# A change to a kernel

A Trainium2 kernel in raw Bass. Each change is traced through the code before it is run; then its result is given, and at the end why.

## The inputs

From the reference program:

~~~python
D_MODEL = 1024
BATCH = 1
SEQ = 256
DEPTH = 2
RET_HEADS = 4
RET_DK = 64
RET_DV = 128
RET_CHUNK = 128
RET_THETA = 10000.0
DSA_HEADS = 8
DSA_KV_HEADS = 2
DSA_DH = 64
DSA_ROT = DSA_DH // 4
ROPE_THETA = 500000.0
IDX_HEADS = 4
IDX_DH = 64
IDX_ROT = IDX_DH // 4
TOPK_MAX = 256
Q_BLOCK = 128
GLA_HEADS = 4
GLA_DK = 64
GLA_DV = 128
GLA_RANK = 16
GLA_TAU = 16.0
GLA_CHUNK = 64
N_BRANCH = 3
RMS_EPS = 1e-6
RET_W = RET_HEADS * RET_DV
DSA_W = DSA_HEADS * DSA_DH
GLA_W = GLA_HEADS * GLA_DV
IN_WIDTH = sum(w for _, w in IN_SPLITS)
CTX_LEN = 256
GRID_W = 64
ROPE_BASE = 10000.0
NORM_EPS = 1e-6
NEG_INF = -1e30
A_HEADS = 8
A_KV_HEADS = 2
A_HEAD_DIM = 64
A_WIDTH = A_HEADS * A_HEAD_DIM
A_KV_WIDTH = A_KV_HEADS * A_HEAD_DIM
WINDOW = 128
A_BLOCK = 128
B_GROUPS = 8
B_WIDTH = D_MODEL // 2
B_GROUP_DIM = B_WIDTH // B_GROUPS
CHUNK = 128
EVEN_MIX = A_WIDTH + B_WIDTH
EVEN_IN = A_WIDTH + 2 * A_KV_WIDTH + 2 * B_WIDTH + EVEN_MIX
C_HEADS = 16
C_NOPE = 64
C_ROPE = 32
C_V = 64
def setup_inputs(seed=0):
    out = dict(first_inputs(seed))
    for name, value in second_inputs(seed + 1).items():
        if name != "x":
            out[name + "_2"] = value
    return out
def setup_inputs(seed=0):
    import zlib
    import numpy as np
    out = dict(_drawn_inputs(seed))
    spreads = {}
    factors = {'pre_norm': 5.281,
     'post_norm': 8.0,
     'gla_w_lr': 8.0,
     'gla_b_lr': 8.0,
     'w_br_dsa': 3.219,
     'ctx_2': 3.865,
     'norm_g_2': 4.465,
     'b_ada_2': 4.242,
     'sink0_2': 8.0,
     'gm_ln_g_2': 8.0,
     'gm_ln_b_2': 8.0,
     'gm_bs_2': 8.0,
     'q_norm_2': 8.0,
     'w_qb_2': 2.836,
     'kv_norm_2': 8.0}
    for name, (base, spread) in spreads.items():
        noise = np.random.default_rng([zlib.crc32(name.encode()), seed]).standard_normal(out[name].shape)
        drawn = base * np.exp(spread * noise) if base else spread * noise
        out[name] = __import__('jax').numpy.asarray(drawn.astype(out[name].dtype))
    for name, factor in factors.items():
        out[name] = (out[name] * factor).astype(out[name].dtype)
    return out
~~~

## The kernel

This version passes the check below. Parts that the changes do not touch are left out, as marked.

~~~python
from contextlib import ExitStack
import numpy as np
import concourse.bass as bass
from concourse import mybir
from concourse.alu_op_type import AluOpType as ALU
F32 = mybir.dt.float32
F32R = mybir.dt.float32r
I32 = mybir.dt.int32
U8 = mybir.dt.uint8
ACT = mybir.ActivationFunctionType
AX = mybir.AxisListType.X
P = 128
D = 1024
KD = D // P
S = 256
TT = S // P
CT = 256 // P
DEPTH = 2
# ... lines 19 to 22 left out
RING = 3
SLOT = 4096
# ... lines 25 to 33 left out
MERGES = 6
# ... lines 35 to 42 left out
SLOT1 = {_n: _s for _n, _, _s in RING1}
SPLIT_FROM = (2, 1)
SHIFTS = 4
# ... lines 46 to 52 left out
NT = TT + CT
# ... lines 54 to 62 left out
E_WIDE = ("e_g0", "e_g1", "e_o0", "e_o1")
E_ROWS_AT = {11: 0, 12: 1}
# ... lines 65 to 68 left out
BUFFERS, PIECE = 4, 512
# ... lines 70 to 76 left out
MLA_HEADS, MLA_QK, MLA_NOPE, MLA_V = 16, 96, 64, 64
# ... lines 78 to 80 left out
HALVES = [1, 2, 4, 8, 16, 32, 64]
# ... lines 82 to 84 left out
PARTS = [0, 4, 0, 2, 4, 6]
# ... lines 86 to 91 left out
N_COLS = 249
CONDS, GROUP, PICK = 3, 32, 16
# ... lines 94 to 98 left out
    def __init__(self, units, before=None):
# ... lines 100 to 111 left out
def units_of_layer1(l):
# ... lines 113 to 131 left out
    proj = ["ret_g0", "ret_g1", "dsa_g0", "dsa_g1", "gla_g0", "gla_g1"]
    for m in range(MERGES):
        proj += [f"merge{m}0", f"merge{m}1"]
    for g, name in enumerate(proj):
        u.append((name, g % 2 + {"merge4": 6, "merge5": 2}.get(name[0:6], 0)))
        if g < len(gap):
            u += gap[g]
        if name.startswith("merge") and name.endswith("1"):
# ... lines 140 to 146 stand in the diff
        for t in range(TT):
# ... lines 148 to 157 stand in the diff
def units_of_layer_e():
    n = [0, 0]
    def turn():
        n[0] += 1
        return 2 + (n[0] - 1) % 6
    def proj():
        n[1] += 1
        return (n[1] - 1) % 2
# ... lines 166 to 198 left out
def units_of_layer_o():
    n = [4, 0]
    def turn():
        n[0] += 1
        return 2 + (n[0] - 1) % 6
    def proj():
        n[1] += 1
        return (n[1] - 1) % 2
# ... lines 207 to 233 stand in the diff
            return ctx.enter_context(nc.semaphore(name))
        def pool_of(stack):
            return lambda name, shape, dt=F32: stack.enter_context(nc.sbuf_tensor(name, shape, dt))
        def first_of(name, shape, dt=F32):
            with ExitStack() as own:
                return own.enter_context(nc.sbuf_tensor(name, shape, dt))
# ... lines 240 to 246 left out
        ident = sb("ident", [P, P])
        ones = sb("ones", [P, P])
        col = sb("col", [P, N_COLS])
        cst = sb("cst", [P, KD, GROUP])
        mod = sb("mod", [P, 24, 2])
        pw = sb("pw", [P, 2])
        one = ExitStack()
        sb1 = pool_of(one)
# ... lines 255 to 263 left out
        with ExitStack() as shared:
            G = pool_of(shared)("G", [P, TT, 3 * D])
        sb1("g_rows", [P, 4 * D])
        hT = sb1("hT", [P, KD, S])
        L = sb1("L", [P, 2, 512])
        PT = sb1("PT", [P, 2, 512])
# ... lines 270 to 277 left out
        RS = sb1("RS", [P, 2, 384])
# ... lines 279 to 281 left out
        wl_all = sb1("wl_all", [RANK, DEPTH, 256])
        wl = sb1("wl", [RANK, 256])
        lay = sb1("lay", [P, LAYC])
        hsc = sb1("hsc", [P, KD])
        hsh = sb1("hsh", [P, KD])
        gpo = sb1("gpo", [P, KD])
        gpb = sb1("gpb", [P, D])
        posf = sb1("posf", [P, TT])
        ang = sb1("ang", [P, TT, 40])
        turn = sb1("turn", [P, TT, 40])
        cosT = sb1("cosT", [P, TT, 40])
        sinT = sb1("sinT", [P, TT, 40])
        st = sb1("st", [P, 96])
# ... lines 295 to 314 left out
        retT = retqkv[:, 0, :].rearrange("p (k s) -> p k s", k=4)
# ... lines 316 to 322 stand in the diff
        LG = G[:, 0, 2560:3072].rearrange("p (f s) -> p f s", f=2)
# ... lines 324 to 329 stand in the diff
        decay = kc[:, K_DECAY:K_DECAY + 1536].rearrange("p (h c) -> p h c", h=4)
# ... lines 331 to 338 left out
        Y2 = first_of("Y2", [P, NT, D])
# ... lines 340 to 344 left out
        LP = first_of("LP", [P, 12, 512])
# ... lines 346 to 350 left out
        gbr = sb2("gbr", [P, 2, D])
# ... lines 352 to 375 left out
        oqT = sbo("oqT", [MLA_QK, MLA_HEADS, S])
        ova = sbo("ova", [P, NT, D])
# ... lines 378 to 380 left out
        y_hi, y_lo = xhi1, hT2_low[:, :, S:2 * S]
# ... lines 382 to 388 stand in the diff
        e_rot = kk[:, K_EROT:K_EROT + 128].rearrange("p (q t c) -> p q t c", q=2, t=TT)
# ... lines 390 to 392 left out
        fing = gbr[:, 1, :]
# ... lines 394 to 408 left out
        def event(name):
            if name not in E_:
                E_[name] = sem(name)
            return E_[name]
        pro = Units([(f"{s}ada{m}", (2, 3, 0, 1)[m]) for m in range(SHIFTS) for s in ("s_", "")])
        lay1 = []
        for l in range(DEPTH):
            lay1.append(Units(units_of_layer1(l), lay1[-1] if lay1 else pro))
        le = Units(units_of_layer_e(), lay1[-1])
        lo = Units(units_of_layer_o(), le)
        BASE2 = len(CH0) + DEPTH * len(CH1)
        def conds(l, m):
            return (1, 2) if l == DEPTH - 1 and m < SHIFTS else (0, 1)
        PLAIN = [(l, m) for l in range(DEPTH) for m in range(MERGES) if not summed_on_pe(l, m)]
        SUMS1 = len(PLAIN)
        def sum_number(l, m):
            return PLAIN.index((l, m)) + 1
        def chunk2(name):
            return [n for n, _, _ in CH2].index(name)
        SLOT2 = {name: (BASE2 + at) % RING for name, _, at in CH2}
# ... lines 429 to 449 left out
        def out_piece(h, i):
            slot = SLOT1[f"out{h}"]
# ... lines 452 to 483 left out
        def last_piece(q):
            h, i = q // 4, q % 4
            slot = SLOT2[f"o_o{h}"]
# ... lines 487 to 510 left out
        def filled(eng, u, name):
            b, n = u.count(name)
            eng.wait_ge(bank_full[b], n + 1)
            return bank[b]
        def emptied(eng, u, name):
            b, n = u.count(name)
            eng.wait_ge(bank_free[b], n + 2)
        def free(u, name):
            return bank_free[u.at[name][0]]
# ... lines 520 to 523 left out
        def _(sp):
            def load(n, slot, width):
                sp.dma_start(ring[:, slot, 0:width], weights[n][:, 0:width]).then_inc(slot_full[slot], 16)
            sp.dma_start(col[:], cols).then_inc(event("col_in"), 16)
            for c in range(RING):
                load(c, c, CH0[c][1])
                if c == 1:
                    sp.dma_start(X[:, 0:TT, :], x.rearrange("(t p) d -> p t d", p=P)).then_inc(event("x_in"), 16)
# ... lines 532 to 534 left out
            for l in range(DEPTH):
                for c, (name, width) in enumerate(CH1):
# ... lines 537 to 540 left out
                    for old in previous1(name):
                        if old in SPLIT1:
                            sp.wait_ge(event("lo1_ready"), l * len(PIECES1) + SPLIT1[old])
                        elif old.startswith("ada") and not summed_on_pe(l, int(old[3])):
                            sp.wait_ge(event("ada_sum"), sum_number(l, int(old[3])))
                        else:
                            filled(sp, lay1[l], last1(old))
# ... lines 548 to 553 stand in the diff
            last2.update({n: (lo, unit) for n, unit in (("o_kv", f"o_kv{NT - 1}"), ("o_q", "o_q1"), ("o_kvb", f"ov{NT - 1}1"),
                                                        ("o_qb", "oqb12"), ("o_g0", "o_g01"), ("o_g1", "o_g11"))})
            filled(sp, lay1[-1], "br111")
            sp.dma_start(X[:, TT:NT, :], context.rearrange("(t p) d -> p t d", p=P)).then_inc(event("ctx_in"), 16)
            for c, (name, width, _) in enumerate(CH2):
                if c < RING:
                    filled(sp, lay1[-1], ("out00", "out10", "out11")[c])
                for old in previous(name):
                    if old.startswith("adah"):
                        sp.wait_ge(event("ada_sum"), SUMS1 + int(old[4]) - 3)
# ... lines 564 to 569 stand in the diff
            sp.wait_ge(event("x2_ready"), NT)
            sp.dma_start(fing, k2[:, N_K2:N_K2 + D]).then_inc(event("fing_in"), 16)
            for t in range(TT):
                sp.wait_ge(event("out_ready"), t + 1)
                sp.dma_start(out[0, t * P:(t + 1) * P, :], Y2[:, t, :]).then_inc(stored, 16)
            sp.wait_ge(stored, 16 * TT)
# ... lines 576 to 578 left out
        def _(pe):
            def begin(u, name):
                b, n = u.count(name)
                pe.wait_ge(bank_free[b], n + 1)
                return bank[b]
            def done(u, name, ins):
                ins.then_inc(bank_full[u.at[name][0]], 1)
# ... lines 586 to 597 left out
            def ada(u, name, rows):
                emptied(pe, u, "s_" + name)
                ada_columns(u, name, rows, sel)
            def ada_summed(u, name, rows, count):
                pe.wait_ge(event("ada_sum"), count)
                ada_columns(u, name, rows, ones[:, 0:PICK])
            def ada1(l, m):
                if summed_on_pe(l, m):
                    ada(lay1[l], f"ada{m}", msum[m % 2])
                else:
                    ada_summed(lay1[l], f"ada{m}", msum[m % 2], sum_number(l, m))
# ... lines 609 to 623 left out
            def project_split(name, l, part=None):
                for q, (n, i, width) in enumerate(PIECES1):
# ... lines 626 to 631 left out
                    rows = PIECE // width
# ... lines 633 to 669 left out
            for l in range(DEPTH):
# ... lines 671 to 867 left out
                for name in ("ret_g", "dsa_g", "gla_g") + tuple(f"merge{m}" for m in range(MERGES)):
                    split = name[0:5] == "merge" and int(name[5]) >= SPLIT_FROM[l]
                    slot = None if name in SPLIT1 or split else landed(name)
                    for t in range(TT):
# ... lines 872 to 875 left out
                        else:
                            project(u, f"{name}{t}", slot, t, 512)
                        gap(g)
                        g += 1
                    if name.startswith("merge"):
# ... lines 881 to 887 stand in the diff
                    for t in range(TT):
                        emptied(pe, u, f"{name}{t}")
                        for h in range(2):
                            ps = begin(u, f"br{b}{t}{h}")
                            for k in range(4):
                                mm = pe.matmul(ps[:, :], branchT[b][:, k, t * P:(t + 1) * P],
# ... lines 894 to 902 stand in the diff
                        ps = begin(u, f"yT{t}{h}")
# ... lines 904 to 910 stand in the diff
                        emptied(pe, u, f"yT{t}{h}")
# ... lines 912 to 950 left out
            def gate_rows(u, v, diag, count):
                pe.wait_ge(event("diag_ready"), count)
                for h in range(2):
                    ps = begin(u, f"gb{v}{h}")
                    done(u, f"gb{v}{h}", pe.matmul(ps[:, :], ones[:], diag[:, 4 * h:4 * h + 4, :], start=True, stop=True))
            u = le
            turn_x2(u, 3, E_ORDER[2])
            slot = landed2("e_kv")
# ... lines 959 to 1042 left out
            for g in range(E_STEPS):
# ... lines 1044 to 1046 left out
                if g in E_SUMS:
                    ada_rows(u, E_SUMS[g], landed2(E_SUMS[g]))
# ... lines 1049 to 1055 stand in the diff
                if g == 0:
                    for j in range(2):
# ... lines 1058 to 1069 left out
                if g == 4:
                    slot = landed2("e_ws")
# ... lines 1072 to 1090 left out
            for i, name in enumerate(O_STEPS):
                t = int(name[-1])
                if name[0] == "x":
                    turn_x2(u, NT + t + 1, t)
# ... lines 1095 to 1101 stand in the diff
                    ps = begin(u, f"o_g{n}{j}")
                    for a in range(2):
                        for k in range(KD):
                            at = k * 512 + (2 * j + a) * P
                            mm = pe.matmul(ps[:, a * S:(a + 1) * S], ring[:, slot, at:at + P], hT2[:, k, 0:S],
# ... lines 1107 to 1116 left out
            slot = landed2("o_kvb")
# ... lines 1118 to 1130 left out
            slot = landed2("o_qb")
# ... lines 1132 to 1140 left out
            pe.wait_ge(event("oq_rot"), 1)
            for j in range(8):
# ... lines 1143 to 1149 stand in the diff
                emptied(pe, u, f"on{h}")
            for t in range(NT):
# ... lines 1152 to 1181 left out
            for p in range(MLA_HEADS + 3):
# ... lines 1183 to 1188 left out
                if p < MLA_HEADS:
                    for i in (2 * p, 2 * p + 1):
# ... lines 1191 to 1198 stand in the diff
                for h in range(2):
                    project_last(t, h, 4 if 2 * t + h < 3 else 0, KD)
        @block.scalar
        def _(act):
            steps = [0]
            def step(ins):
                steps[0] += 1
                ins.then_inc(event("act_step"), 1)
            def settle():
                act.wait_ge(event("act_step"), steps[0])
            act.dma_start(ident[:], ident_in).then_inc(event("x_in"), 16)
# ... lines 1210 to 1213 left out
            def copy_out(u, name, dst, func=ACT.Copy, scale=1.0):
                ps = filled(act, u, name)
                n = int(np.prod(dst.shape[1:]))
                act.activation(dst, shape_like(ps[0:dst.shape[0], 0:n], dst), func, scale=scale).then_inc(free(u, name), 1)
# ... lines 1218 to 1226 left out
            def scale_x1(l, t):
                act.wait_ge(event("hmod_ready"), l + 1)
                ps = filled(act, lay1[l], f"xT{t}0")
                for k in range(4):
                    ins = act.activation(hT[:, k, t * P:(t + 1) * P], ps[:, k * P:(k + 1) * P], ACT.Identity,
                                         bias=hsh[:, k:k + 1], scale=hsc[:, k:k + 1])
# ... lines 1233 to 1244 left out
            def scale_x2(u, n, t):
# ... lines 1246 to 1248 left out
                for k in range(4):
                    ins = act.activation(hT2[:, k, t * P:(t + 1) * P], ps[:, k * P:(k + 1) * P], ACT.Identity,
                                         bias=hsh2[:, v, k:k + 1], scale=hsc2[:, v, k:k + 1])
# ... lines 1252 to 1255 left out
            for l in range(DEPTH):
# ... lines 1257 to 1374 left out
                for name in ("ret_g", "dsa_g", "gla_g") + tuple(f"merge{m}" for m in range(MERGES)):
                    for t in range(TT):
# ... lines 1377 to 1408 left out
                        if g == 12:
                            branch_out("glaT", glaT)
                            for r in range(TT):
                                emptied(act, u, f"merge2{r}")
                                act.activation(G[:, r, 0:1536], G[:, r, 0:1536], ACT.Sigmoid).then_inc(event("g_sig"), 1)
# ... lines 1414 to 1424 left out
                for t in range(TT):
                    for h in range(2):
# ... lines 1427 to 1434 stand in the diff
                        settle()
                        if 2 * t + h:
                            act.wait_ge(event("o_ssq"), (l * TT + t) * 2 + h)
                        act.activation(L[:, 0, :], ps[:, :], ACT.Square, accum_out=st[:, 72 + 2 * t + h:73 + 2 * t + h]).then_inc(event("o_ssq"), 1)
                    act.wait_ge(event("o_part"), l * TT + (t + 1))
                    act.wait_ge(event("o_ssq"), (l * TT + t) * 2 + 2)
                    act.activation(st[:, 78 + t:79 + t], st[:, 73 + 2 * t:74 + 2 * t], ACT.Sqrt, scale=1.0 / D,
                                   bias=st[:, 76 + t:77 + t]).then_inc(event("o_std"), 1)
                    if l + 1 < DEPTH:
                        norm_x1(l + 1, t)
                        scale_x1(l + 1, t)
                    elif t == 0:
# ... lines 1447 to 1450 left out
            def copy_rows(u, name, dst, ps, func=ACT.Copy, **more):
                act.activation(dst, ps, func, **more).then_inc(free(u, name), 1)
# ... lines 1453 to 1524 left out
            for g in range(E_STEPS):
# ... lines 1526 to 1538 left out
                if g < 12:
                    for i in (2 * g, 2 * g + 1):
                        t, heads = E_UNITS[i]
                        act.wait_ge(event("e_max"), i + 1)
                        if t < TT:
                            h = heads[0]
                            act.activation(L2e[:, i % 4, :], L2e[:, i % 4, :], ACT.Exp, bias=mx2[:, t, h:h + 1],
                                           accum_out=sm2[:, t, h:h + 1]).then_inc(event("e_exp"), 1)
                        else:
                            ps = filled(act, u, f"el{i}")
                            for a, h in enumerate(heads):
                                ins = act.activation(L2e[:, i % 4, a * 256:(a + 1) * 256], ps[:, a * 256:(a + 1) * 256], ACT.Exp,
                                                     bias=mx2[:, t, h:h + 1], scale=0.125, accum_out=sm2[:, t, h:h + 1])
# ... lines 1552 to 1578 left out
            for t in range(NT):
                emptied(act, u, f"o_kv{t}")
                act.activation(PT2[:, t, 0:P], okv[:, t, 0:P], ACT.Square, accum_out=st2[:, 32 + t:33 + t]).then_inc(event("o_ssq2"), 1)
            for t in range(TT):
                emptied(act, u, f"o_q{t}")
# ... lines 1584 to 1589 stand in the diff
            copy_rows(u, "kvT", kvT, ps[:, :], ACT.Copy, scale=col[:, C_KVN:C_KVN + 1])
            ps = filled(act, u, "kpT")
# ... lines 1592 to 1606 left out
            for j in range(2):
                copy_out(u, f"o_g1{j}", og[:, 4 + 2 * j:6 + 2 * j, :], func=ACT.Silu)
            for j in range(0, 8, 2):
# ... lines 1610 to 1615 stand in the diff
                if q == 0:
                    act.wait_ge(event("ada_sum"), SUMS1 + 2)
# ... lines 1618 to 1622 left out
            for p in range(MLA_HEADS + 5):
                if 2 <= p < MLA_HEADS + 2:
                    for i in (2 * p - 4, 2 * p - 3):
                        t, h = O_UNITS[i]
                        copy_out(u, f"mp{i}", PT3[:, h % 4, :, t])
                if p < MLA_HEADS:
                    for i in (2 * p, 2 * p + 1):
                        t, h = O_UNITS[i]
                        act.wait_ge(event("o_max"), i + 1)
# ... lines 1632 to 1640 stand in the diff
                    values_high((p - 6) // 2)
            for t in range(TT):
                act.wait_ge(event("x3_ready"), t + 1)
                act.activation(f_sq[t], X[:, t, :], ACT.Square, accum_out=st2[:, t:t + 1]).then_inc(event("f_ssq"), 1)
# ... lines 1645 to 1647 left out
        def _(pool):
            steps = [0]
            def step(ins):
                steps[0] += 1
                ins.then_inc(event("pool_step"), 1)
            def settle():
                pool.wait_ge(event("pool_step"), steps[0])
# ... lines 1655 to 1765 left out
            pool.tensor_tensor(pw[:, 1:2], ident[:, 0:1], ident[:, 0:1], ALU.mult).then_inc(event("oq_rot"), 1)
        @block.vector
        def _(dve):
            steps = [0]
            def step(ins):
                steps[0] += 1
                ins.then_inc(event("dve_step"), 1)
            def settle():
                dve.wait_ge(event("dve_step"), steps[0])
# ... lines 1775 to 1779 left out
            layv = col[:, C_LAY:C_LAY + DEPTH * LAYC].rearrange("p (l c) -> p l c", l=DEPTH)
            def mod_out(u, name, m, which, picked):
                ps = filled(dve, u, name)
                v, n = picked
                dve.tensor_tensor(mod[:, 4 * m:4 * m + 4, 0:n],
# ... lines 1785 to 1795 stand in the diff
                        if k == KD - 1:
# ... lines 1797 to 1805 stand in the diff
                dve.memset(bank[b][:, :], 0.0).then_inc(bank_free[b], 1)
            dve.wait_ge(event("x_in"), 32)
            for t in range(TT):
                dve.tensor_copy(mod[:, 16:17, t], ident[:, 0:1]).then_inc(event("x_ready"), 1)
            def norm_x1(l, t):
                dve.wait_ge(event("x_ssq"), l * TT + (t + 1))
                dve.tensor_scalar(st[:, 2 + t:3 + t], st[:, t:t + 1], 1.0 / D, EPS, ALU.mult, ALU.add).then_inc(event("x_var"), 1)
# ... lines 1813 to 1815 left out
                dve.tensor_scalar(Y[:, t, :], X[:, t, :], st[:, 6 + t:7 + t], None, ALU.mult).then_inc(event("xn_ready"), 1)
            def modulate1(l):
# ... lines 1818 to 1820 left out
                dve.tensor_copy(hsh[:], mod[:, 0:8, 0]).then_inc(event("hmod_ready"), 1)
# ... lines 1822 to 1859 left out
            for l in range(DEPTH):
# ... lines 1861 to 1987 left out
                def gla_take(i):
                    kind = LEVELS[i]
                    for r in range(2):
                        ps = filled(dve, u, f"g{i}_{r}")
                        if kind == "cross":
                            dve.tensor_copy(AT[:, r, 2], ps[:, 0:2 * P].rearrange("p (j c) -> p j c", j=2)).then_inc(free(u, f"g{i}_{r}"), 1)
# ... lines 1994 to 2002 left out
                        ins.then_inc(free(u, f"g{i}_{r}"), 1)
# ... lines 2004 to 2006 left out
                gla_sub(1)
# ... lines 2008 to 2014 stand in the diff
                                      ALU.add).then_inc(event(kind + "_var"), 1)
                    dve.wait_ge(event(kind + "_std"), l + 1)
                    step(dve.reciprocal(st[:, at + 24:at + 32], st[:, at + 16:at + 24]))
                    gated(o, st[:, at + 24:at + 32], 4, gate, ready, silu)
                def gated(o, factor, heads, gate, ready, silu):
                    dve.wait_ge(event("silu_ready"), l * 3 + silu)
                    for t in range(TT):
# ... lines 2022 to 2025 left out
                        dve.tensor_tensor(tmp.rearrange("p (h d) -> p h d", h=heads),
                                          ps[:, :].rearrange("p (h d) -> p h d", h=heads),
                                          factor[:, t * heads:(t + 1) * heads].unsqueeze(2).broadcast_to([P, heads, w]),
                                          ALU.mult).then_inc(free(u, f"{o}{t}"), 1)
# ... lines 2030 to 2033 left out
                for name in ("ret_g", "dsa_g", "gla_g") + tuple(f"merge{m}" for m in range(MERGES)):
                    for t in range(TT):
# ... lines 2036 to 2067 left out
                        if g == 8:
                            emptied(dve, u, "g8_0")
                            emptied(dve, u, "g8_1")
                            dve.tensor_copy(st[:, 95:96], AT[:, 1, 2, 1, 127:128]).then_inc(event("at_ready"), 1)
# ... lines 2072 to 2075 left out
                        if g == 12:
                            filled(dve, u, "do1")
                            dve.wait_ge(event("dexp"), l * 6 + 6)
                            step(dve.reciprocal(st[:, 80:96], sm[:].rearrange("p t h -> p (t h)")))
                            gated("do", st[:, 80:96], 8, dsag, "dsa_ready", 2)
                        g += 1
                    if name.startswith("merge"):
# ... lines 2083 to 2091 stand in the diff
                        dve.wait_ge(event("out_high"), 8 * l + 4 * h + i + 1)
                        dve.tensor_tensor(rest, w, whole, ALU.subtract).then_inc(event("out_low"), 1)
                dve.wait_ge(event("g_sig"), l * 2 + 2)
                emptied(dve, u, f"merge{MERGES - 1}0")
                emptied(dve, u, f"merge{MERGES - 1}1")
                for b in range(3):
                    for t in range(TT):
                        for h in range(2):
# ... lines 2100 to 2103 left out
                            dve.tensor_tensor(yv if b == 0 else gv, ps[:, :], gv, ALU.mult).then_inc(free(u, name), 1)
# ... lines 2105 to 2109 left out
                            ins = dve.tensor_tensor(yv, yv, gv, ALU.add)
                            if b == 2 and h == 1:
                                ins.then_inc(event("y_ready"), 1)
                            else:
# ... lines 2114 to 2127 stand in the diff
                        ps = filled(dve, u, f"yT{t}{h}")
# ... lines 2129 to 2134 stand in the diff
                        ps = filled(dve, u, f"out{t}{h}")
                        for i in range(2):
                            emptied(dve, u, f"gb{i}")
                        c = slice(h * 512, (h + 1) * 512)
                        dve.wait_ge(event("o_ssq"), (l * TT + t) * 2 + h + 1)
                        dve.tensor_tensor(Y[:, t, c], ps[:, :], gpb[:, c], ALU.mult).then_inc(free(u, f"out{t}{h}"), 1)
                        if h == 0:
                            dve.tensor_scalar(st[:, 76 + t:77 + t], st[:, 72 + 2 * t:73 + 2 * t], 1.0 / D, EPS,
                                              ALU.mult, ALU.add).then_inc(event("o_part"), 1)
# ... lines 2144 to 2148 left out
                    dve.scalar_tensor_tensor(X[:, t, :], Y[:, t, :], st[:, 8 + t:9 + t], X[:, t, :], ALU.mult, ALU.add).then_inc(event("x_ready"), 1)
# ... lines 2150 to 2165 left out
            def diagonal(dst, v):
                dve.tensor_tensor(dst, ident[:].unsqueeze(1).broadcast_to([P, KD, P]),
                                  mod[:, 16:24, v].unsqueeze(2).broadcast_to([P, KD, P]), ALU.mult).then_inc(event("diag_ready"), 1)
# ... lines 2169 to 2309 left out
            for h in range(2):
                for t in range(NT):
# ... lines 2312 to 2329 left out
                    else:
                        settle()
                        add_half(u, "eout", t, 1, t // TT, e_tmp[t % 2]).then_inc(event("x2_ready"), 1)
            u = lo
            dve.wait_ge(event("x2_ready"), NT)
# ... lines 2335 to 2341 stand in the diff
            dve.wait_ge(event("o_std2"), 1)
# ... lines 2343 to 2349 left out
            for t in range(TT):
                ins = dve.tensor_scalar(oqa[:, t, :], oqa[:, t, :], st2[:, 62 + t:63 + t], None, ALU.mult)
# ... lines 2352 to 2358 stand in the diff
            for t in range(NT):
                ps = filled(dve, u, f"ov{t}1")
                dve.tensor_copy(ova[:, t, 512:1024], ps[:, :]).then_inc(free(u, f"ov{t}1"), 1)
# ... lines 2362 to 2376 stand in the diff
                    emptied(dve, u, f"o_g1{i}")
                ps = filled(dve, u, f"mo{j}")
                dve.tensor_tensor(hT2[:, j, 0:S], ps[:, 0:S], og[:, j, :], ALU.mult).then_inc(free(u, f"mo{j}"), 1)
# ... lines 2380 to 2422 left out
def lay_out(i):
    w = []
    cols1 = lambda l, n: i["w_in"][l][:, IN1[n][0]:IN1[n][0] + IN1[n][1]]
    ada = [i["ada_w"][0], i["ada_w"][1], i["w_ada_2"][0], i["w_ada_2"][1]]
# ... lines 2427 to 2474 left out
    weights = np.zeros((len(w), P, SLOT), np.float32)
# ... lines 2476 to 2479 left out
    cols = np.zeros((P, N_COLS), np.float32)
# ... lines 2481 to 2495 left out
    k1 = np.zeros((P, N_K1), np.float32)
# ... lines 2497 to 2509 left out
    gmask = np.zeros((P, len(HALVES), P), np.float32)
# ... lines 2511 to 2513 left out
    k2 = np.zeros((P, N_K2 + D), np.float32)
    for at, half in ((K_EROT, 16), (K_OROT, 8)):
        inv = f(10000.0) ** (-np.arange(half, dtype=f) / f(half))
        for t in range(TT):
            tok = t * P + a
            for rc, p in enumerate((tok // 64, tok % 64)):
                ang = p.astype(f)[:, None] * inv[None, :]
                for q, v in enumerate((np.cos(ang), np.sin(ang))):
                    c0 = at + (q * TT + t) * 2 * half + rc * half
                    k2[:, c0:c0 + half] = v
    k2[:, K_NEAR + P:K_NEAR + 2 * P] = np.where(a[None, :] <= a[:, None], 0.0, NEG)
    k2[:, K_NEAR + 512:K_NEAR + 512 + P] = np.where(a[:, None] <= a[None, :], 0.0, NEG)
# ... lines 2526 to 2535 stand in the diff
    from concourse.bass_utils import run_bass_kernel_spmd as _run
    arrays = {"in_" + k: np.ascontiguousarray(v) for k, v in lay_out({k: np.asarray(v) for k, v in inputs.items()}).items()}
# ... lines 2538 to 2542 left out
~~~

## The check

Each version is built for the chip and then run in the instruction-level simulator with its race detector on. The run must end, and the outputs must be finite and agree with the reference within bounds. A version can fail by a data race, a semaphore race, a deadlock, NaN or inf, wrong values, a read of memory that it has not written, or a refusal by the build. The simulator fills memory that was never written with NaN and refuses most reads of bytes that still belong to an earlier tile. The race detector takes semaphore waits and drains, with what follows from them, as order. Queue order serves between TensorE's matmuls and transposes, except in the row-tile case below; on another engine it does not order a compute instruction's write after an earlier compute instruction's read, whatever the distance. It also counts as data races, when nothing orders them, two engines on one PSUM bank and 32-partition quadrant, reads included; two matmuls from different row tiles of one tiling mode into one bank and quadrant; and two Pool instructions in which different Q7 cores both read or both write the same 16 partitions, the cores being counted from each operand's start partition. A wait on an engine's compute instruction covers its earlier compute instructions. Most reads of SBUF or PSUM bytes last written under another tensor's name are refused, padding included.

## Change 1, to the kernel above

~~~diff
--- before.py
+++ after.py
@@ -140,7 +140,7 @@
             m = int(name[5])
             if summed_on_pe(l, m):
                 u.append((f"s_ada{m}", 0 if m else 1))
-            if m:
+            if 0 < m <= SHIFTS:
                 u.append((f"ada{m - 1}", 1))
     n = 4
     for b in range(3):
@@ -148,10 +148,7 @@
             for h in range(2):
                 u.append((f"br{b}{t}{h}", n % 8))
                 n += 1
-        if b == 0:
-            u.append((f"ada{MERGES - 1}", n % 8))
-            n += 1
-    u += [("gb0", n % 8), ("gb1", (n + 1) % 8)]
+    u += [("gb0", 2), ("gb1", 3)]
     u += [(f"yT{t}{h}", 4 + 2 * t + h) for t in range(TT) for h in range(2)]
     u += [("out00", 0), ("out01", 1), ("out10", 2), ("out11", 3)]
     return u
@@ -207,27 +204,25 @@
     u = [(f"xT{t}{h}", turn()) for t in range(2) for h in range(2)]
     for name in O_STEPS:
         u += [(f"{name}{h}", turn()) for h in range(2)] if name[0] == "x" else [(name, proj())]
-    u += [("adah4", proj()), ("o_g00", proj()), ("o_g01", proj())]
+    u += [("gb00", proj()), ("o_g00", proj()), ("o_g01", proj())]
     u += [("kvT", turn()), ("kpT", turn())]
     u += [(f"on{h}", turn()) for h in range(MLA_HEADS)]
     u += [(f"ov{t}{h}", turn()) for t in range(NT) for h in range(2)]
     u += [("qaT", turn())]
     u += [(f"oqb{t}{c}", turn()) for t in range(TT) for c in range(3)]
     u += [(f"o_g1{t}", proj()) for t in range(TT)]
-    u += [(f"oqT{j}", turn()) for j in range(8)] + [("adah5", proj())]
+    u += [(f"oqT{j}", turn()) for j in range(8)] + [("gb01", proj())]
     for p in range(MLA_HEADS + 3):
         if 2 <= p < MLA_HEADS + 2:
             u += [(f"mp{2 * p - 4}", 6), (f"mp{2 * p - 3}", 7)]
         if p < MLA_HEADS:
             b = (4, 0)[p % 2]
             u += [(f"ml{2 * p}", b), (f"ml{2 * p + 1}", b + 1)]
-        if p == 0:
-            u += [(f"gb0{h}", proj()) for h in range(2)]
         if p >= 4 and p % 2 == 0:
             u.append((f"mo{p // 2 - 2}", 2 + (p // 2) % 2))
     u += [("oout00", 4), ("oout01", 5), ("oout10", 0), ("oout11", 1)]
     return u
-def build(nc, x, weights, cols, k1, gmask, ident_in, wlr, context, k2, out):
+def build(nc, x, weights, cols, k1, gmask, ident_in, wlr, context, k2, gate_in, out):
     ctx = ExitStack()
     with ctx:
         def sem(name):
@@ -316,7 +311,6 @@
         dsaT = glav[:].rearrange("p t c -> p (t c)").rearrange("p (k s) -> p k s", k=4)
         glaT = dsaqkv[:].rearrange("p t c -> p (t c)")[:, 0:1024].rearrange("p (k s) -> p k s", k=4)
         branchT = [retT, dsaT, glaT]
-        DG = G[:, 0, 0:D].rearrange("p (k s) -> p k s", k=KD)
         RI = G[:, 0, 0:1536]
         Z = G[:, 0, 1536:2048].rearrange("p (f s) -> p f s", f=2)
         AZ = G[:, 0, 2048:2560].rearrange("p (f s) -> p f s", f=2)
@@ -324,6 +318,8 @@
         Yf = Y[:].rearrange("p t d -> p (t d)")
         msum = [retqkv[:, 1, 512 * b:512 * b + 512] for b in range(2)]
         rt = Yf.rearrange("p (q n) -> p q n", q=4)
+        gate_bias = PT[:].rearrange("p f s -> p (f s)")
+        post_row = hT[:].rearrange("p k s -> p (k s)")[:, 0:D]
         gmf = G[:, 0, 0:len(HALVES) * P].rearrange("p (n c) -> p n c", n=len(HALVES))
         E = [Yf[:, 512 * i:512 * i + 512].rearrange("p (f s) -> p f s", f=2) for i in range(2)]
         QL = [Yf[:, 1024 + 512 * i:1536 + 512 * i].rearrange("p (f s) -> p f s", f=2) for i in range(2)]
@@ -382,7 +378,7 @@
         f_sq = [LP[:, 2 * t:2 * t + 2, :].rearrange("p a c -> p (a c)") for t in range(TT)]
         q2 = Y2[:].rearrange("p t d -> p (t d)")[:, 0:TT * 1536].rearrange("p (t c) -> p t c", t=TT)
         DG2 = [Y2[:, v, :].rearrange("p (k c) -> p k c", k=KD) for v in range(2)]
-        DG3 = Y2[:, NT - 1, :].rearrange("p (k c) -> p k c", k=KD)
+        gate_bias2 = LP[:, 8:10, :].rearrange("p a c -> p (a c)")
         L2e, PT2e = hT2[:, 0:4, :], hT2[:, 4:8, :]
         e_tmp = [eu[:, 2 + i, :] for i in range(2)]
         msum3 = [L2[:, m, :] for m in range(2)]
@@ -548,6 +544,11 @@
                     slot = SLOT1[name]
                     sp.dma_start(ring[:, slot, 0:width],
                                  weights[l * len(CH1) + (len(CH0) + c)][:, 0:width]).then_inc(slot_full[slot], 16)
+                    if name == "merge5":
+                        filled(sp, lay1[l], "do1")
+                        filled(sp, lay1[l], f"merge{SPLIT_FROM[l] - 1}1")
+                        sp.dma_start(gate_bias, gate_in[2 * l]).then_inc(event("gate_in"), 16)
+                        sp.dma_start(post_row, gate_in[2 * l + 1]).then_inc(event("gate_in"), 16)
             last2 = {name: (le, "gs3" if name == "e_ws" else "s_" + name if name[0] == "a" else
                             f"eout{NT - 1}{name[3]}" if name[2] == "o" else
                             f"{name}{NT - 1}" if name[2] == "g" else f"{name}{E_ORDER[-1]}") for name, _, _ in CHE}
@@ -564,6 +565,9 @@
                     else:
                         filled(sp, last2[old][0], last2[old][1])
                 load(BASE2 + c, SLOT2[name], width)
+                if name == "o_q":
+                    filled(sp, le, f"eout{NT - 1}0")
+                    sp.dma_start(gate_bias2, gate_in[2 * DEPTH]).then_inc(event("gate_in"), 16)
                 if c == RING - 1:
                     sp.wait_ge(event("x_ready"), (DEPTH + 1) * TT)
                     sp.dma_start(kk[:], k2[:, 0:N_K2]).then_inc(event("kk_in"), 16)
@@ -881,7 +885,7 @@
                         m = int(name[5])
                         if summed_on_pe(l, m):
                             ada_rows(u, f"ada{m}", landed(f"ada{m}"))
-                        if m > 0:
+                        if 0 < m <= SHIFTS:
                             ada1(l, m - 1)
                 for b, name in enumerate(("retT", "dsaT", "glaT")):
                     slot = landed(f"br{b}")
@@ -894,9 +898,6 @@
                                                ring[:, slot, k * D + h * 512:k * D + h * 512 + 512],
                                                start=(k == 0), stop=(k == 3))
                             done(u, f"br{b}{t}{h}", mm)
-                    if b == 0:
-                        ada1(l, MERGES - 1)
-                pe.wait_ge(event("diag_ready"), l + 1)
                 for t in range(TT):
                     pe.wait_ge(event("y_ready"), l * TT + (t + 1))
                     for h in range(2):
@@ -904,7 +905,8 @@
                         done(u, f"yT{t}{h}", turn_blocks(ps, [Y[:, t, (4 * h + i) * P:(4 * h + i + 1) * P] for i in range(4)]))
                     for h in range(2) if t == 0 else ():
                         ps = begin(u, f"gb{h}")
-                        done(u, f"gb{h}", pe.matmul(ps[:, :], ones[:], DG[:, 4 * h:4 * h + 4, :], start=True, stop=True))
+                        pe.wait_ge(event("ada_sum"), sum_number(l, SHIFTS + h))
+                        done(u, f"gb{h}", pe.matmul(ps[:, :], ones[:], msum[h], start=True, stop=True))
                 slots = [landed("out0"), landed("out1")]
                 for t in range(TT):
                     for h in range(2):
@@ -1049,7 +1051,7 @@
                 if g in E_ADA:
                     ada(u, E_ADA[g], e_rows(E_ADA[g]))
                 if g in E_ROWS_AT:
-                    gate_rows(u, E_ROWS_AT[g], DG2[E_ROWS_AT[g]], DEPTH + E_ROWS_AT[g] + 1)
+                    gate_rows(u, E_ROWS_AT[g], DG2[E_ROWS_AT[g]], E_ROWS_AT[g] + 1)
                 if 2 <= g < 14:
                     e_turn(2 * g - 4)
                     e_turn(2 * g - 3)
@@ -1095,7 +1097,11 @@
                     continue
                 turned_x2(u, t)
                 project2(u, name, landed2(name[:-1]), t, 160 if name[2] == "k" else 256)
-            ada_summed(u, "adah4", msum3[0], SUMS1 + 1)
+            def gate_row(h):
+                pe.wait_ge(event("ada_sum"), SUMS1 + h + 1)
+                ps = begin(u, f"gb0{h}")
+                done(u, f"gb0{h}", pe.matmul(ps[:, :], ones[:], msum3[h], start=True, stop=True))
+            gate_row(0)
             def gates_turned(n):
                 slot = landed2(f"o_g{n}")
                 for j in range(2):
@@ -1143,7 +1149,7 @@
                 ps = begin(u, f"oqT{j}")
                 done(u, f"oqT{j}", turn_blocks(ps, [q2[:, t, h * MLA_QK:(h + 1) * MLA_QK] for h in (2 * j, 2 * j + 1)
                                                     for t in range(TT)]))
-            ada_summed(u, "adah5", msum3[1], SUMS1 + 2)
+            gate_row(1)
             for j in range(8):
                 emptied(pe, u, f"oqT{j}")
             for h in range(MLA_HEADS):
@@ -1191,8 +1197,6 @@
                         t, h = O_UNITS[i]
                         ps = begin(u, f"ml{i}")
                         done(u, f"ml{i}", pe.matmul(ps[:, :], oqT[:, h, t * P:(t + 1) * P], okT[:, h, :], start=True, stop=True))
-                if p == 0:
-                    gate_rows(u, 0, DG3, DEPTH + 3)
                 if p >= 4 and p % 2 == 0:
                     o_values(p // 2 - 2)
             for t in range(TT):
@@ -1427,8 +1431,6 @@
                         ps = filled(act, u, f"yT{t}{h}")
                         act.activation(y_high[:, 4 * h:4 * h + 4, t * P:(t + 1) * P], ps[:, :].rearrange("p (k c) -> p k c", k=4),
                                        ACT.Copy).then_inc(event("y_high_ready"), 1)
-                    for h in range(2) if t == 0 else ():
-                        copy_out(u, f"gb{h}", gpb[:, h * 512:(h + 1) * 512])
                 for t in range(TT):
                     for h in range(2):
                         ps = filled(act, u, f"out{t}{h}")
@@ -1584,6 +1586,7 @@
                 act.activation(PT2[:, t, 256:512], oqa[:, t, :], ACT.Square, accum_out=st2[:, 36 + t:37 + t]).then_inc(event("o_ssq2"), 1)
             act.wait_ge(event("o_var2"), 1)
             act.activation(st2[:, 48:54], st2[:, 40:46], ACT.Sqrt).then_inc(event("o_std2"), 1)
+            copy_out(u, "gb00", gbr[:, 0, 0:512])
             for j in range(2):
                 copy_out(u, f"o_g0{j}", og[:, 2 * j:2 * j + 2, :])
             ps = filled(act, u, "kvT")
@@ -1610,6 +1613,7 @@
                 ps = filled(act, u, f"oqT{j}")
                 copy_rows(u, f"oqT{j}", oqT[:, 2 * j:2 * j + 2, :], ps[0:MLA_QK, :].rearrange("p (a b) -> p a b", a=2),
                           ACT.Copy, scale=MLA_SCALE)
+            copy_out(u, "gb01", gbr[:, 0, 512:1024])
             def last_high(q):
                 if q % 4 == 0:
                     arrived2(act, f"o_o{q // 4}")
@@ -1632,9 +1636,6 @@
                         ps = filled(act, u, f"ml{i}")
                         copy_rows(u, f"ml{i}", L2[:, i % 4, :], ps[:, :], ACT.Exp, bias=mx2[:, t, h:h + 1],
                                   accum_out=sm2[:, t, h:h + 1])
-                if p == 0:
-                    for h in range(2):
-                        copy_out(u, f"gb0{h}", gbr[:, 0, h * 512:(h + 1) * 512])
                 if p % 2 and p < MLA_HEADS:
                     last_high(p // 2)
                 if p >= 6 and p % 2 == 0:
@@ -1785,11 +1786,13 @@
                                   ps[:, 0:4 * PICK].rearrange("p (j c) -> p j c", j=4)[:, :, v:v + n],
                                   adab[:, which, 4 * m:4 * m + 4].unsqueeze(2).broadcast_to([P, 4, n]),
                                   ALU.add).then_inc(free(u, name), 1)
-            def mod_sum(slot, rows, v):
+            def mod_sum(slot, rows, v, bias=None):
                 for k in range(KD):
                     w = ring[:, slot, k * 512:(k + 1) * 512]
-                    if k == 0:
+                    if k == 0 and bias is None:
                         step(dve.tensor_scalar(rows, w, cst[:, k, v:v + 1], None, ALU.mult))
+                    elif k == 0:
+                        step(dve.scalar_tensor_tensor(rows, w, cst[:, k, v:v + 1], bias, ALU.mult, ALU.add))
                     else:
                         settle()
                         ins = dve.scalar_tensor_tensor(rows, w, cst[:, k, v:v + 1], rows, ALU.mult, ALU.add)
@@ -1797,9 +1800,9 @@
                             ins.then_inc(event("ada_sum"), 1)
                         else:
                             step(ins)
-            def mod_sum2(name, rows, v):
+            def mod_sum2(name, rows, v, bias):
                 arrived2(dve, name)
-                mod_sum(SLOT2[name], rows, v)
+                mod_sum(SLOT2[name], rows, v, bias)
             dve.memset(ones[:], 1.0).then_inc(event("ones_ready"), 1)
             dve.memset(cst[:], 0.0).then_inc(event("c_clear"), 1)
             for b in (2, 3, 0, 1, 4, 5, 6, 7):
@@ -2008,7 +2011,10 @@
                 def chunk_sum(m):
                     if not summed_on_pe(l, m):
                         arrived1(dve, f"ada{m}", l)
-                        mod_sum(SLOT1[f"ada{m}"], msum[m % 2], conds(l, m)[0])
+                        if m >= SHIFTS:
+                            dve.wait_ge(event("gate_in"), 32 * (l + 1))
+                        bias = gate_bias[:, (m - SHIFTS) * 512:(m - SHIFTS + 1) * 512] if m >= SHIFTS else None
+                        mod_sum(SLOT1[f"ada{m}"], msum[m % 2], conds(l, m)[0], bias)
                 def head_norm(kind, o, at, gate, ready, silu):
                     dve.wait_ge(event(kind + "_ssq"), l + 1)
                     dve.tensor_scalar(st[:, at + 8:at + 16], st[:, at:at + 8], 1.0 / P, EPS, ALU.mult,
@@ -2083,9 +2089,8 @@
                         m = int(name[5])
                         if m == MERGES - 1:
                             chunk_sum(m)
-                        if m > 0:
-                            own = m - 1 >= SHIFTS
-                            mod_out(u, f"ada{m - 1}", m - 1, l if own else l + 1, conds(l, m - 1))
+                        if 0 < m <= SHIFTS:
+                            mod_out(u, f"ada{m - 1}", m - 1, l + 1, conds(l, m - 1))
                 def out_rest(h):
                     for i in range(4):
                         w, whole, rest = out_piece(h, i)
@@ -2114,14 +2119,6 @@
                                 step(ins)
                     if b == 1:
                         out_rest(0)
-                    if b == 0:
-                        mod_out(u, f"ada{MERGES - 1}", MERGES - 1, l, (0, 1))
-                        emptied(dve, u, f"ada{MERGES - 2}")
-                        emptied(dve, u, f"ada{MERGES - 1}")
-                        step(dve.tensor_tensor(gpo[:], mod[:, 16:24, 0], lay[:, 8:16], ALU.mult))
-                        settle()
-                        dve.tensor_tensor(DG, ident[:].unsqueeze(1).broadcast_to([P, KD, P]),
-                                          gpo[:].unsqueeze(2).broadcast_to([P, KD, P]), ALU.mult).then_inc(event("diag_ready"), 1)
                 for t in range(TT):
                     for h in range(2):
                         dve.wait_ge(event("y_high_ready"), (l * TT + t) * 2 + h + 1)
@@ -2129,6 +2126,10 @@
                         c = slice(t * P, (t + 1) * P)
                         dve.tensor_tensor(xlo1[:, 4 * h:4 * h + 4, c], ps[:, :].rearrange("p (k c) -> p k c", k=4),
                                           y_high[:, 4 * h:4 * h + 4, c], ALU.subtract).then_inc(free(u, f"yT{t}{h}"), 1)
+                    for h in range(2) if t == 0 else ():
+                        ps = filled(dve, u, f"gb{h}")
+                        c = slice(h * 512, (h + 1) * 512)
+                        dve.tensor_tensor(gpb[:, c], ps[:, :], post_row[:, c], ALU.mult).then_inc(free(u, f"gb{h}"), 1)
                 out_rest(1)
                 for t in range(TT):
                     for h in range(2):
@@ -2335,7 +2336,8 @@
             norm_x2(1, O_ORDER, O_PARTS, 1)
             for t in range(2, NT):
                 scale_x2(u, 1, t)
-            mod_sum2("adah4", msum3[0], 1)
+            dve.wait_ge(event("gate_in"), 32 * DEPTH + 16)
+            mod_sum2("adah4", msum3[0], 1, gate_bias2[:, 0:512])
             dve.wait_ge(event("o_ssq2"), NT + TT)
             step(dve.tensor_scalar(st2[:, 40:44], st2[:, 32:36], 1.0 / 128, EPS, ALU.mult, ALU.add))
             dve.tensor_scalar(st2[:, 44:46], st2[:, 36:38], 1.0 / 256, EPS, ALU.mult, ALU.add).then_inc(event("o_var2"), 1)
@@ -2352,7 +2354,6 @@
                 if t < TT - 1:
                     step(ins)
             ins.then_inc(event("oqa_ready"), 1)
-            mod_out(u, "adah4", 4, 3, (1, 1))
             for h in range(1, MLA_HEADS, 2):
                 ps = filled(dve, u, f"on{h}")
                 dve.tensor_copy(okT[0:MLA_NOPE, h, :], ps[0:MLA_NOPE, :]).then_inc(free(u, f"on{h}"), 1)
@@ -2362,15 +2363,11 @@
             for t in range(TT):
                 ps = filled(dve, u, f"oqb{t}1")
                 dve.tensor_copy(q2[:, t, 512:1024], ps[:, :]).then_inc(free(u, f"oqb{t}1"), 1)
-            mod_sum2("adah5", msum3[1], 1)
+            mod_sum2("adah5", msum3[1], 1, gate_bias2[:, 512:1024])
             for j in range(1, 8, 2):
                 ps = filled(dve, u, f"oqT{j}")
                 dve.tensor_scalar(oqT[:, 2 * j:2 * j + 2, :], ps[0:MLA_QK, :].rearrange("p (a b) -> p a b", a=2), MLA_SCALE, None,
                                   ALU.mult).then_inc(free(u, f"oqT{j}"), 1)
-            mod_out(u, "adah5", 5, 3, (1, 1))
-            emptied(dve, u, "adah4")
-            emptied(dve, u, "adah5")
-            diagonal(DG3, 0)
             def o_gated(j):
                 dve.wait_ge(event("osilu"), 1)
                 for i in range(2):
@@ -2526,10 +2523,15 @@
     k2[:, K_LNG:K_LNG + 512] = i["gm_ln_g_2"][0][None, :]
     k2[:, K_LNB:K_LNB + 512] = i["gm_ln_b_2"][0][None, :]
     k2[:, N_K2:] = i["final_g_2"][None, :]
+    gates = np.zeros((2 * DEPTH + 1, P, D), np.float32)
+    for l in range(DEPTH):
+        gates[2 * l, 0] = i["ada_b"][l][2 * D:]
+        gates[2 * l + 1] = i["post_norm"][l][None, :]
+    gates[2 * DEPTH, 0] = i["b_ada_2"][1][2 * D:]
     return {
         "x": i["x"][0], "weights": weights,
         "cols": cols, "k1": k1, "gmask": gmask, "ident": np.eye(P, dtype=np.float32),
-        "wlr": np.ascontiguousarray(i["gla_w_lr"].transpose(1, 0, 2)), "context": i["ctx_2"][0], "k2": k2,
+        "wlr": np.ascontiguousarray(i["gla_w_lr"].transpose(1, 0, 2)), "context": i["ctx_2"][0], "k2": k2, "gates": gates,
     }
 def kernel(**inputs):
     import concourse.bacc as _bacc
~~~

### Trace

1. Hunks in order.
- units_of_layer1: ada4 leaves the list; ada5 also goes; gb0/gb1 get banks 2, 3.
- units_of_layer_o: adah4 becomes gb00, adah5 becomes gb01; the two gb0 units at p == 0 go.
- build: new argument gate_in; DG and DG3 go; views gate_bias (PT, 1024 floats), post_row (hT, 1024 of 2048), gate_bias2 (LP[:, 8:10], 1024).
- SP: two DMAs after merge5 per layer and one after o_q, on gate_in.
- PE: ada4/ada5 and diag_ready waits go; gb{h} is ones times msum[h]; gate_row replaces adah4/adah5 and the DG3 rows.
- ACT: gb copies leave layer 1; gb00 and gb01 move earlier.
- DVE: mod_sum takes a bias; mod_out for 4, 5 and the diagonal go; gpb is formed from PSUM and post_row.
- Host: array gates [5, 128, 1024].

2. Do the unit list and the three issue places agree on ada? The list, PE and DVE all use `0 < m <= SHIFTS`, so m = 1..4 gives ada0..ada3. The layer-end ada5 is gone from list, PE and DVE. Consistent.

3. Banks of the tail. n starts at 4: br0 takes 4,5,6,7; br1 takes 0,1,2,3; br2 takes 4,5,6,7. gb0 is on bank 2 after br110, gb1 on bank 3 after br111. yT takes 4..7, out 0..3, so out10 and out11 follow gb0 and gb1. PE issues yT00, yT01, gb0, gb1, yT10, yT11, out: the order within every bank equals the list. `begin` waits for bank_free from DVE's br read; out10 waits for DVE's gb0 read. No bank sees two engines at once.

4. DVE meets yT00, yT01, gb0, gb1, yT10, yT11, the same order as PE. gb needs ada_sum, which DVE raised earlier in merge5. No cycle there.

5. Is gpb ordered on DVE against itself? The reads wait `emptied(dve, u, f"gb{i}")`, which DVE's own increment on free(gb) meets. The write in layer 1 follows layer 0's reads through x_ready, ACT and PE and back to a `filled` on DVE. Closed.

6. Removed waits. The old block had emptied(ada4), emptied(ada5), a step and a settle on DVE, and diag_ready on PE. Could modulate1 now read mod without a wait? chunk_sum(5) runs after mod_out(ada3); at k = 1 its `settle()` waits for a step issued after that mod_out, and a wait covers earlier instructions of that engine. PE's diag_ready is replaced by y_ready, raised later by DVE than the old diagonal was.

7. msum lifetime. msum[0] (m = 4) and msum[1] (m = 5) are retqkv[:, 1, 0:1024]. Their earlier readers are ada2 and ada3, whose mod_out on DVE waits `filled` before the overwrite. They must now live until gb. retT uses retqkv[:, 0]. Layer 1's retqkv writes come after later PE results, so they follow gb. Whether out_piece uses these bytes is in lines left out.

8. gate_in counts. Layer 0 waits 32, layer 1 waits 64, the last 80. With two DMAs sharing it, 32 is reached only when both gave all 16, as the Trainium skill says of a full count. Layer 1's DMAs follow do1 of layer 1, which lies after DVE's layer 0 wait; the fifth follows eout30. No wait can be met by another's increments.

9. gate_bias overwrites PT. The DMA waits for do1, the last probability product on PE; PE had waited for PT's writers. Other scratch use of PT is not printed. DVE reads it after gate_in. The next PT writer is in layer 1, behind x_ready.

10. post_row overwrites hT. SP waits for merge11 in layer 0 and merge01 in layer 1; later merges are split (`int(name[5]) >= SPLIT_FROM[l]`). All earlier unsplit PE reads are covered by that wait. What project_split reads is left out. scale_x1 rewrites hT only after norm_x1 for the next layer, which follows DVE's x_ready, later than DVE's read of post_row.

11. Could SP lock up? It needs do1 (DVE takes it at g == 12, in merge3) and at most merge11, all before merge5 in PE order. DVE's chunk_sum(4) waits for gate_in. A cycle would need merge5's slot to wait for ada4's sum, or chunk_sum(4) to precede DVE work that do1 needs. Slot order and the place of chunk_sum(4) are left out, so nothing printed closes a cycle.

12. Values. Only row 0 of gates[2l] holds the bias and `ones` sums 128 partitions, so it is added once. Columns 2D.. split 0:512 for m = 4 and 512:1024 for m = 5. conds(l, 4) is (0, 1), so v = 0 as before. Every partition of gb gets the gate row, and post_row carries post_norm on every partition: the old gate times lay[:, 8:16], if that slice is post_norm. scalar_tensor_tensor takes two SBUF inputs at partition 0, legal; the gpb multiply has one PSUM input.

13. Layer o. gb00 and gb01 take the proj places of adah4 and adah5, so the later banks are unchanged; the removed pair was the last user of proj. PE, list and ACT orders agree: gb00 before o_g00, gb01 after the oqT copies. ACT writes gbr[:, 0] after o_std2, which needs o_var2, issued by DVE after its x2_ready wait, so the E reads of gbr are over. fing is gbr[:, 1], disjoint.

14. diag_ready is raised twice now in E, and the counts are E_ROWS_AT + 1 = 1, 2. Matches. q2 used Y2's first 3072 floats; removing DG3 frees only the rest.

15. gate_bias2 is written and read under LP. ACT's last_high comes after copy_out gb01, hence after adah5's sum. Whether E's second half or the o buffers share those bytes is left out; SP waits for eout30, the end of the first half (h is the outer loop). msum3 in L2 is rewritten by ACT only after ml, which PE issues after gb01.

16. Dictionary order ends context, k2, gates, matching build's arguments; the call itself is left out.

17. Nothing printed fails. The riskiest new access is the DMA into hT, closed by `filled(sp, lay1[l], f"merge{SPLIT_FROM[l] - 1}1")` for the unsplit reads; next is LP[:, 8:10] while E's second half runs. The forecast is a pass, with remaining risk in unseen aliases.

Verdict before the run: it passes the check (chance of passing: 66 in 100).

### Result

The version failed with a data race.

~~~text
RaceCondition: Single-core race (core 0)
WRITE(hT) without proper synchronization with prior op WRITE(G) which is Activation instruction #190, but this WRITE is only synchronized with Activation instructions through #186. The current op is SDMA packets on HWDGE queue of SP (qSPDynamicHW) engines 0,1,2,3,4,5,6,7,8,9,10,11,12,13,14,15 (#27 on engine 0).
Prior Instruction I-5814 : ACT Activation wait:S[bank_free1]>=14 out=[dt.float32@G_set+3072:[[6144, 128], [1, 1536]]] in=[dt.float32@G_set+3072:[[6144, 128], [1, 1536]], 0, 1, 0] func=ActivationFunctionType.Sigmoid  update:S[g_sig]++1
Current Instruction I-102 :  SP DMACopy out=[dt.float32@hT_set:[[2048, 128], [1, 1024]]] in=[dt.float32@in_gates_set+131072:[[1024, 128], [1, 1024]]] queue=qSPDynamicHW mode=Copy oob_is_err=True cce_op=AluOpType.bypass single_packet=False ant_dge_precooked=True  update:S[gate_in]+=16
~~~

## Trying a fix

The current op is the SP DMA into `post_row`, hT's first 1024 columns. The prior op is the ACT `Sigmoid` on `G[:, 1, 0:1536]`, instruction #190; the DMA is ordered only through ACT #186. G has 6144 columns and leaves its stack before `g_rows` (4096) and hT (2048) are placed, so hT is likely `G[:, 1, 1024:3072]`, and `post_row` covers `G[:, 1, 1024:2048]`. Neither `do1` nor `merge{SPLIT_FROM[l] - 1}1` covers that sigmoid, and DVE still reads those gates in the branch loop, so waiting for the sigmoid alone would destroy them. The change's choice of hT set this off. With the load kept after merge5, the repair must supply a row free from merge5 until `gb0`. `gpb` has exactly D columns and receives the product anyway, so post_norm can land there and be scaled in place, without a late SP wait.

~~~diff
--- before.py
+++ after.py
@@ -320,5 +320,5 @@
         rt = Yf.rearrange("p (q n) -> p q n", q=4)
         gate_bias = PT[:].rearrange("p f s -> p (f s)")
-        post_row = hT[:].rearrange("p k s -> p (k s)")[:, 0:D]
+        post_row = gpb[:]
         gmf = G[:, 0, 0:len(HALVES) * P].rearrange("p (n c) -> p n c", n=len(HALVES))
         E = [Yf[:, 512 * i:512 * i + 512].rearrange("p (f s) -> p f s", f=2) for i in range(2)]
~~~

The DMA no longer touches G's bytes. Layer 0's last DVE reads of `gpb` precede `x_ready`, on which layer 1's `do1` depends, so the new write is ordered after them. DVE has waited for `gate_in` before it multiplies each half in place, and both halves keep their post_norm values until then. The main risks are a left-out scratch view of `gpb`, of PT under `gate_bias`, or of `LP[:, 8:10]` under `gate_bias2`, which the first fault may have hidden. Chance of passing: 70 in 100.

The patched version passed the check.

The run confirms that moving `post_row` to `gpb` cures the fault while keeping the change's aim; the patched version was not run on a chip. Any views of `gpb`, PT and `LP[:, 8:10]` such as the forecast feared would lie in left-out lines, and no race showed there. Nothing is given up. Among what is left to tidy: `filled(sp, lay1[l], f"merge{SPLIT_FROM[l] - 1}1")` served the unsplit reads of hT, and `post_row` no longer needs it.

## Why change 1 failed

The rule: bytes are free for a load only when no tensor placed on them, under any name, still holds a live value there, and none is written there before the loaded value is used. Two names share these bytes, because the stack of `G` closes at once and its floats are handed out again.

SP had no order after the sigmoid, and order after it would not have sufficed. A row loaded before the gates are written would be overwritten by them, and one loaded after would destroy live gates. Held back past the branch products, the load would deadlock, since DVE's `chunk_sum(m)` waits on `gate_in` for both loads. A chip would compute wrong values; likely, not run.

Before the change no printed load entered `hT` while `G` held gates, and post_norm came from `lay[:, 8:16]`. In `gpb`, layer 0's reads on DVE come before layer 1's load through `x_ready`, and `gate_in` stands before each product.

The trace in hindsight. Step 10 went wrong. Its "All earlier unsplit PE reads are covered by that wait" speaks only of reads of `hT`, and is not what failed; the step treated `hT` as memory used only under its own name. It listed readers of `hT` and its next writer, `scale_x1`, and did not ask what else lies on those bytes.

The printed lines `with ExitStack() as shared:` and `sb1("g_rows", [P, 4 * D])`, followed by `hT`, point to the overlap: 6144 - 4096 = 2048, exactly the size of `hT`. The printed sigmoid on `G[:, r, 0:1536]` with r = 1 then ends at float 4607, inside `post_row`.

Step 17 picked out the right access but, like step 10, closed it only against the unsplit reads, and its "Nothing printed fails" was untrue.

To carry over. When a change loads new data into an existing buffer, compute its byte range from the allocation order and stack scopes, then check every tensor placed on those bytes for a live value or a write before the new data is used, not only accesses under the buffer's own name.
